# A change to a kernel

A Trainium2 kernel in raw Bass. Each change is traced through the code before it is run; then its result is given, and at the end why.

## The inputs

From the reference program:

~~~python
D_MODEL = 1024
BATCH = 1
SEQ = 256
DEPTH = 2
N_A_LAYERS = DEPTH // 2
N_B_LAYERS = DEPTH - N_A_LAYERS
N_DENSE = (DEPTH + 1) // 2
N_MOE = DEPTH // 2
RMS_EPS = 1e-6
A_HEADS = 4
A_INNER = D_MODEL
A_HEAD_DIM = A_INNER // A_HEADS
A_CONV = 4
A_CHUNK = 64
B_HEADS = 16
B_HEAD_DIM = D_MODEL // B_HEADS
B_KV_GROUPS = 4
B_REP = B_HEADS // B_KV_GROUPS
CMP_LEN = 32
CMP_STRIDE = 16
CMP_HIDDEN = 256
SEL_BLOCK = 64
SEL_TOPN = 16
WINDOW = 512
NSA_Q_BLOCK = 32
FORCED_SCORE = 1e4
FFN_DENSE = 2816
N_EXPERTS = 8
TOP_K = 2
FFN_EXPERT = 3584
FFN_TOKEN_BLOCK = 128
kernel_name = "yoco_mlstm_nsa_moe_block"
_drawn_inputs = setup_inputs
def setup_inputs(seed: int = 0) -> dict:
    key = jax.random.key(seed)
    ks = jax.random.split(key, 24)
    f32 = jnp.float32
    def nrm(k, shape, s):
        return jax.random.normal(k, shape, f32) * s
    D = D_MODEL
    HD = B_HEADS * B_HEAD_DIM
    GD = B_KV_GROUPS * B_HEAD_DIM
    i_bias = nrm(ks[4], (N_A_LAYERS, A_HEADS), 0.1)
    f_bias = jnp.linspace(3.0, 6.0, A_HEADS, dtype=f32)[None, :] + nrm(ks[5], (N_A_LAYERS, A_HEADS), 0.1)
    return {
        "x": nrm(ks[0], (BATCH, SEQ, D), 1.0),
        "norm_mix": 1.0 + nrm(ks[1], (DEPTH, D), 0.02),
        "norm_ffn": 1.0 + nrm(ks[2], (DEPTH, D), 0.02),
        "a_w_in": nrm(ks[3], (N_A_LAYERS, D, 4 * A_INNER + 2 * A_HEADS), D ** -0.5),
        "a_b_gate": jnp.concatenate([i_bias, f_bias], axis=-1),
        "a_conv": nrm(ks[6], (N_A_LAYERS, A_CONV, 2 * A_INNER), A_CONV ** -0.5),
        "a_norm_h": 1.0 + nrm(ks[7], (N_A_LAYERS, A_INNER), 0.02),
        "a_w_out": nrm(ks[8], (N_A_LAYERS, A_INNER, D), A_INNER ** -0.5),
        "norm_kv": 1.0 + nrm(ks[9], (D,), 0.02),
        "b_w_kv": nrm(ks[10], (D, 6 * GD), D ** -0.5),
        "b_cmp_pos": nrm(ks[11], (CMP_LEN, 2, B_HEAD_DIM), 0.02),
        "b_cmp_w1": nrm(ks[12], (2, CMP_LEN * B_HEAD_DIM, CMP_HIDDEN), (CMP_LEN * B_HEAD_DIM) ** -0.5),
        "b_cmp_w2": nrm(ks[13], (2, CMP_HIDDEN, B_HEAD_DIM), CMP_HIDDEN ** -0.5),
        "b_w_q": nrm(ks[14], (N_B_LAYERS, D, HD + 3 * B_HEADS), D ** -0.5),
        "b_b_gate": nrm(ks[15], (N_B_LAYERS, 3 * B_HEADS), 0.02),
        "b_w_out": nrm(ks[16], (N_B_LAYERS, HD, D), HD ** -0.5),
        "f_w_gu": nrm(ks[17], (N_DENSE, D, 2 * FFN_DENSE), D ** -0.5),
        "f_w_down": nrm(ks[18], (N_DENSE, FFN_DENSE, D), FFN_DENSE ** -0.5),
        "m_router": nrm(ks[19], (N_MOE, D, N_EXPERTS), D ** -0.5),
        "m_w_gu": nrm(ks[20], (N_MOE, N_EXPERTS, D, 2 * FFN_EXPERT), D ** -0.5),
        "m_w_down": nrm(ks[21], (N_MOE, N_EXPERTS, FFN_EXPERT, D), FFN_EXPERT ** -0.5),
        "norm_final": 1.0 + nrm(ks[22], (D,), 0.02),
    }
def setup_inputs(seed=0):
    import zlib
    import numpy as np
    out = dict(_drawn_inputs(seed))
    spreads = {}
    factors = {'norm_kv': 2.724, 'b_cmp_pos': 3.321, 'b_b_gate': 5.025, 'norm_final': 2.824}
    for name, (base, spread) in spreads.items():
        noise = np.random.default_rng([zlib.crc32(name.encode()), seed]).standard_normal(out[name].shape)
        drawn = base * np.exp(spread * noise) if base else spread * noise
        out[name] = __import__('jax').numpy.asarray(drawn.astype(out[name].dtype))
    for name, factor in factors.items():
        out[name] = (out[name] * factor).astype(out[name].dtype)
    return out
~~~

## The kernel

This version passes the check below. Parts that the changes do not touch are left out, as marked.

~~~python
import concourse.bass as bass
from concourse import mybir
from contextlib import ExitStack
P = 128
D, T = 1024, 256
NT, KD = T // P, D // P
HA, DA = 4, 256
HB, DB, G, R = 16, 64, 4, 4
NC_, CL, CS = 15, 32, 16
CH = 256
# ... lines 11 to 27 stand in the diff
C_BG = C_BIF + 2
C_POS = C_BG + 48
# ... lines 30 to 33 left out
def trunk(nc, x, packed, wts, moe, norm_ffn1, norm_final, out):
    F32, FR, I32 = mybir.dt.float32, mybir.dt.float32r, mybir.dt.int32
    ALU, ACT, AX = mybir.AluOpType, mybir.ActivationFunctionType, mybir.AxisListType
# ... lines 37 to 39 left out
    def sb(name, shape, dt=F32, at=None):
        size = 4
        for n in shape[1:]:
            size *= n
        if at is None:
# ... lines 45 to 53 stand in the diff
    ht_lo, _ = sb("ht_lo", [P, KD, T], FR)
    at_hi, a0 = sb("at_hi", [P, 22 * T], FR)
    at_lo, _ = sb("at_lo", [P, 22 * T], FR)
    arena_end = edge[0]
    sg, sg_at = sb("sg", [P, NT, 512])
    av, _ = sb("av", [P, NT, 512])
    pk, pk_at = sb("pk", [P, C_END])
    ws_hi, _ = sb("ws_hi", [P, KD, WS], FR)
    ws_lo, _ = sb("ws_lo", [P, KD, WS], FR)
    ident, _ = sb("ident", [P, P])
    tri_mask, tri_at = sb("tri_mask", [P, T])
    small, small_at = sb("small", [P, 512])
    sel_oh, _ = sb("sel_oh", [P, NT, P], FR)
    slot_iota, _ = sb("slot_iota", [P, P])
    rows, _ = sb("rows", [4, 8, T], F32, sg_at)
    o = a0
    qk, _ = sb("qk", [P, 16, T], F32, o); o += 16 * T * 4
    va, _ = sb("va", [P, NT, HA, DA + 1], F32, o); o += NT * HA * (DA + 1) * 4
    og, _ = sb("og", [P, NT, D], F32, o); o += NT * D * 4
    wd, _ = sb("wd", [P, HA, 384], F32, o); o += HA * 384 * 4
    pd, _ = sb("pd", [P, 2, 384], F32, o); o += 2 * 384 * 4
    nsel, _ = sb("nsel", [4, HA, P], F32, o); o += HA * P * 4
    assert o <= arena_end
    o = a0
    kt, _ = sb("kt", [P, 2, G, T], F32, o); o += 2 * G * T * 4
    vv, _ = sb("vv", [P, NT, 2, G * DB], F32, o); o += NT * 2 * G * DB * 4
    qt, _ = sb("qt", [P, 8, T], F32, o); o += 8 * T * 4
    ct_at = o
    ct, _ = sb("ct", [P, 2, G, T], F32, o); o += 2 * G * T * 4
    xf_at = o
    xf, _ = sb("xf", [P, XW], F32, o); o += (XW * 4 + 31) // 32 * 32
    hidt, _ = sb("hidt", [P, 2, 2, G * NC_], F32, o); o += 4 * G * NC_ * 4
    vbd, _ = sb("vbd", [P, G, R * DB], F32, o); o += G * R * DB * 4
    kc, _ = sb("kc", [P, G * NC_], F32, o); o += 64 * 4
    dat, _ = sb("dat", [P, NT, T], F32, o); o += NT * T * 4
    att, _ = sb("att", [P, 2, 2, 32], F32, o); o += 128 * 4
    gat, _ = sb("gat", [P, NT, 48], F32, o); o += 96 * 4
    coef, _ = sb("coef", [P, 2, 32], F32, o); o += 64 * 4
    assert o <= arena_end, (o, arena_end)
    xc_hi, _ = sb("xc_hi", [P, XW], FR, ct_at)
    xc_lo, _ = sb("xc_lo", [P, XW], FR, sg_at)
    hid, _ = sb("hid", [G * NC_, 2, CH], F32, small_at)
    sc, _ = sb("sc", [P, SC, 512], F32, xf_at)
    ptg = [sb("pt_even", [P, 4, R, P], F32, sg_at)[0], sb("pt_odd", [P, 4, R, P], F32, ct_at)[0]]
    pc, _ = sb("pc", [P, HB, 32], F32, small_at)
    hg_hi, _ = sb("hg_hi", [P, NT, D], FR, a0 + 28 * P * 4)
    hg_lo, _ = sb("hg_lo", [P, NT, D], FR, a0 + 22 * T * 4 + 28 * P * 4)
    pct, _ = sb("pct", [P, NT, 512], F32, xn_at)
    rows_g, _ = sb("rows_g", [P, D], F32, xn_at)
    y_hi, _ = sb("y_hi", [P, D], FR, xn_at)
    y_lo, _ = sb("y_lo", [P, D], FR, xn_at + D * 4)
    g1b, _ = sb("g1b", [P, D], F32, sg_at)
    gfb, _ = sb("gfb", [P, D], F32, ht_at)
    dcb, dcb_at = sb("dcb", [P, NT, HB, NC_])
    cval, _ = sb("cval", [P, NT, NC_])
    ones, _ = sb("ones", [P, P])
    tri1, _ = sb("tri1", [P, P])
    tri8, _ = sb("tri8", [P, NE, NE])
    selt, _ = sb("selt", [P, 2 * P], FR)
    gcol, _ = sb("gcol", [P, 1])
    iot, _ = sb("iot", [P, NE])
    tab, _ = sb("tab", [1, 32], I32)
    posj, _ = sb("posj", [P, NT, COLS])
    gatej, _ = sb("gatej", [P, NT, COLS])
    consts, _ = sb("consts", [P, 4])
    stats, _ = sb("stats", [P, 64])
    cmx, _ = sb("cmx", [P, 2, HB])
    big8, _ = sb("big8", [P, 2, NT * NE * NE], F32, dcb_at)
    rt, _ = sb("rt", [P, 16, NT * NE])
    picks, _ = sb("picks", [P, 12, NE], F32, dcb_at)
    pwork, _ = sb("pwork", [P, NT, 8, NE], F32, dcb_at + 12 * NE * 4)
    sgt, _ = sb("sgt", [P, 2, 4 * CAP_B], F32, pk_at)
    avt, _ = sb("avt", [P, 2, 4 * CAP_B], F32, pk_at + 8 * CAP_B * 4)
    fold, _ = sb("fold", [P, CAP_B], F32, tri_at)
    assert edge[0] <= nc.sbuf_usable_end, edge[0]
    B = [ctx.enter_context(nc.psum_tensor(f"bank{i}", [P, 512], F32)) for i in range(8)]
# ... lines 130 to 132 left out
    s_hi, s_lo, s_used, s_hh = sem("hi_ready"), sem("lo_ready"), sem("slot_used"), sem("half_hi_ready")
# ... lines 134 to 141 left out
    s_y, s_xu = sem("y_ready"), sem("x_updated")
# ... lines 143 to 159 left out
    s_cs, s_cb, s_ce, s_cp = sem("cmp_scores"), sem("cmp_biased"), sem("cmp_exp"), sem("cmp_probs")
    s_ct, s_ctc = sem("cmp_transposed"), sem("cmp_t_copied")
# ... lines 162 to 164 left out
    s_aoh, s_aol = sem("att_out_hi"), sem("att_out_lo")
    s_hgx, s_hgh, s_hgl = sem("gained"), sem("gained_hi"), sem("gained_lo")
    s_lg, s_le, s_lex = sem("logits"), sem("logits_shifted"), sem("logits_exp")
    s_selm, s_rank, s_tab = sem("chosen"), sem("ranked"), sem("jobs_ready")
# ... lines 169 to 174 left out
    QK0, V0, O0, WO0 = 0, 8, 12, 16
    FF0, DN0, KV0, W10, Q0, BO0, N0 = 20, 42, 53, 59, 63, 67, 71
# ... lines 177 to 184 stand in the diff
        if t == 0:
            engine.wait_ge(sem_, c + 1)
        else:
            engine.wait_ge(s_used, n + 1)
    def at_job(i, k, per, plus):
        return i * (2 * per) + (k * per + plus)
    block = ctx.enter_context(nc.Block())
    @block.sync
# ... lines 193 to 199 stand in the diff
        sp.dma_start(pk[:], packed).then_inc(s_pk, 16)
# ... lines 201 to 204 left out
        sp.wait_ge(s_tab, 1)
# ... lines 206 to 229 left out
        def step(ins):
            n[0] += 1
            ins.then_inc(s_pc, 1)
            pool.wait_ge(s_pc, n[0])
        step(g.memset(ident[:], 0.0))
        step(g.affine_select(out=ident[:], in_=ident[:], compare_op=ALU.not_equal, fill=1.0, base=0,
                             pattern=[[-1, P]], channel_multiplier=1))
# ... lines 237 to 241 left out
        step(g.affine_select(out=nsel[:], in_=nsel[:], compare_op=ALU.not_equal, fill=-1.0, base=0,
                             pattern=[[-1, HA], [0, P]], channel_multiplier=1))
        step(g.memset(tri_mask[:], 0.0))
        step(g.affine_select(out=tri_mask[:, 0:P], in_=tri_mask[:, 0:P], compare_op=ALU.is_ge, fill=NEG,
                             base=0, pattern=[[1, P]], channel_multiplier=-1))
# ... lines 247 to 270 left out
        step(g.affine_select(out=tri1[:], in_=tri1[:], compare_op=ALU.is_gt, fill=0.0, base=0,
                             pattern=[[1, P]], channel_multiplier=-1))
        step(g.memset(tri8[:], 1.0))
        step(g.affine_select(out=tri8[:], in_=tri8[:], compare_op=ALU.is_gt, fill=0.0, base=0,
                             pattern=[[1, NE], [-1, NE]], channel_multiplier=0))
# ... lines 276 to 287 left out
        for first in (0, CAP_B):
# ... lines 289 to 297 left out
    def _(act):
# ... lines 299 to 308 left out
        def split_half(n, second):
            if not second:
                act.wait_ge(landed[n % RAW], 16 * (n // RAW + 1))
                act.wait_ge(s_used, n - SPLIT + 1)
            w = slice(1024 * second, 1024 * second + 1024)
            a(w_hi[:, n % SPLIT, w], raw[:, n % RAW, w], ACT.Copy).then_inc(s_hi if second else s_hh, 1)
            if second:
                done[0] += 1
# ... lines 317 to 448 left out
        for i in range(4):
# ... lines 450 to 453 left out
            if i == 1:
                act.wait_ge(s_sf, 1)
                a(sc[0:WS, 2, 0:T], B[2][0:WS, 0:T], ACT.Copy).then_inc(s_sfc, 1)
# ... lines 457 to 460 left out
        def cmp_exp(t):
            act.wait_ge(s_cb, t + 1)
# ... lines 463 to 477 stand in the diff
                act.wait_ge(s_av, grp - 1)
# ... lines 479 to 485 stand in the diff
                  B[4 + grp % 2][0:64, :].rearrange("p (k o q) -> p o k q", k=2, o=2)[:, odd, :, :],
# ... lines 487 to 507 stand in the diff
        group_high(2 * G - 1)
# ... lines 509 to 524 left out
        def gathered_high(n, width=P):
            for h in range(2):
                act.wait_ge(s_gt, n + h + 1)
                a(ht_hi[:, 2 * h:2 * h + 2, :].rearrange("p k (o t) -> p (k o) t", o=2)[:, :, 0:width],
                  B[4 + h][:, :].rearrange("p (k t) -> p k t", k=4)[:, :, 0:width], ACT.Copy).then_inc(s_gah, 1)
        gathered_rows(0)
        gathered_high(0)
        def job(i, kind):
            nxt = [TURN]
            def split(m):
                while nxt[0] <= m:
                    n = N0 + nxt[0]
                    act.wait_ge(landed[n % RAW], at_job(i, kind, 16 * JOB_SLOTS // RAW, 16 * (n // RAW + 1)))
                    act.wait_ge(s_used, at_job(i, kind, JOB_SLOTS, n - SPLIT + 1))
                    a(w_hi[:, n % SPLIT, :], raw[:, n % RAW, :], ACT.Copy).then_inc(s_hi, 1)
                    nxt[0] += 1
            def used(s):
                act.wait_ge(s_used, at_job(i, kind, JOB_SLOTS, N0 + s + 1))
            def job_high(c):
                act.wait_ge(s_tp, at_job(i, kind, 7, 11 + c + 1))
                a(at_hi[:, 4 * c * P:(4 * c + 4) * P], B[4 + c % 2][:, :], ACT.Copy).then_inc(s_tph, 1)
            def silu_t(c):
                act.wait_ge(s_tp, at_job(i, kind, 7, 11 + c + 1))
                a(sgt[:, c % 2, :], B[4 + c % 2][:, 0:4 * CAP_B], ACT.Silu).then_inc(s_sgt, 1)
# ... lines 549 to 558 left out
            if kind == 0:
# ... lines 560 to 567 left out
                split(28 + AHEAD)
                job_high(6)
# ... lines 570 to 591 stand in the diff
            gathered_high(at_job(i, kind, 2, 2), P if kind else CAP_B)
            split(JOB_SLOTS - 1 + AHEAD)
# ... lines 594 to 611 left out
    def _(dve):
        v = nc.vector
        done, ch = [0], [0]
        def split_to(m):
# ... lines 616 to 628 stand in the diff
        def step(ins):
            ch[0] += 1
            ins.then_inc(s_dc, 1)
            dve.wait_ge(s_dc, ch[0])
# ... lines 633 to 644 left out
        def residual(stage, banks, last_slot):
            for n, b in enumerate(banks):
                t, half = divmod(n, 2)
# ... lines 648 to 766 left out
        def token_blocks():
            for c in range(2):
# ... lines 769 to 771 left out
                for g in range(G):
                    src = ct[:, c, g, :]
                    blocks = bass.AP(src.tensor, src.offset, [list(src.ap[0]), [2, 16], [CS, NC_]])
# ... lines 775 to 811 left out
        def cmp_bias(t):
            dve.wait_ge(s_cs, 2 * t + 2)
# ... lines 814 to 839 stand in the diff
                dve.wait_ge(s_at, n - SC + 1)
            dst = sc[:, n % SC, 0:2 * lk].rearrange("p (b k) -> p b k", b=2)
            step(v.scalar_tensor_tensor(
                dst, dat[:, t, 0:lk].rearrange("p (o k) -> p o k", o=1).broadcast_to([P, 2, lk]),
                float(2.0 ** (-8.0 * (h + 1) / HB)), B[n % 3][:, 0:2 * lk].rearrange("p (b k) -> p b k", b=2),
# ... lines 845 to 851 stand in the diff
            v.tensor_tensor(coef[:, :, n:n + 1], coef[:, :, n:n + 1],
                            gat[:, t, 3 * h + 1:3 * h + 3].rearrange("p (b o) -> p b o", o=1), ALU.mult).then_inc(s_cf, 1)
            dve.wait_ge(s_cf, n + 1)
# ... lines 855 to 861 stand in the diff
                v.tensor_tensor(ht_lo[dst], B[4 + grp % 2][0:64, :].rearrange("p (k o q) -> p o k q", k=2, o=2)[:, odd, :, :],
                                ht_hi[dst].bitcast(F32), ALU.subtract).then_inc(s_aol, 1)
        dve.wait_ge(s_const, 4)
# ... lines 865 to 884 stand in the diff
        split_to(N0 - 2 + AHEAD)
# ... lines 886 to 893 left out
        def one_hot(j, cap=P):
# ... lines 895 to 901 left out
        L = r[0]
# ... lines 903 to 906 left out
        for t in range(NT):
            mine = L[:, t, :].rearrange("p (e o) -> p e o", o=1).broadcast_to([P, NE, NE])
            other = L[:, t, :].rearrange("p (o e) -> p o e", o=1).broadcast_to([P, NE, NE])
# ... lines 910 to 922 left out
        cnt = r[7][:, 0, :]
# ... lines 924 to 929 left out
        step(v.tensor_tensor(rf[2], rf[2], rf[5], ALU.mult))
        step(v.tensor_reduce(r[4][:, :, 1], r[2], AX.X, ALU.add))
# ... lines 932 to 999 stand in the diff
                v.tensor_tensor(ht_lo[:, 2 * h:2 * h + 2, :].rearrange("p k t -> p (k t)"), B[4 + h][:, :],
                                ht_hi[:, 2 * h:2 * h + 2, :].rearrange("p k t -> p (k t)").bitcast(F32),
                                ALU.subtract).then_inc(s_gal, 1)
        def gathered_low_b(n):
            for h in range(2):
                dve.wait_ge(s_gah, n + h + 1)
                both = ht_hi[:, 2 * h:2 * h + 2, :].rearrange("p k (o t) -> p (k o) t", o=2)
                v.tensor_tensor(both[:, :, CAP_B:P], B[4 + h][:, :].rearrange("p (k t) -> p k t", k=4)[:, :, CAP_B:P],
                                both[:, :, 0:CAP_B].bitcast(F32), ALU.subtract).then_inc(s_gal, 1)
        gathered_low(0)
        split_to(N0 - 1 + TURN)
        def job(i, kind):
            nxt = [TURN]
            def split(m):
# ... lines 1014 to 1020 stand in the diff
                dve.wait_ge(s_tph, at_job(i, kind, 7, 11 + c + 1))
                dst = slice(4 * c * P, (4 * c + 4) * P)
                v.tensor_tensor(at_lo[:, dst], B[4 + c % 2][:, :], at_hi[:, dst].bitcast(F32), ALU.subtract).then_inc(s_tpl, 1)
# ... lines 1024 to 1030 left out
            def low_b(c):
# ... lines 1032 to 1034 left out
                v.tensor_tensor(both[:, :, CAP_B:P], avt[:, c % 2, :].rearrange("p (k t) -> p k t", k=4),
                                both[:, :, 0:CAP_B].bitcast(F32), ALU.subtract).then_inc(s_tpl, 1)
            if kind == 0:
                for c in range(7):
# ... lines 1039 to 1060 stand in the diff
            else:
                one_hot(bass.ds(i * 2 + (kind + 1), 1), P if kind else CAP_B)
# ... lines 1063 to 1066 left out
                gathered_low_b(at_job(i, kind, 2, 2))
# ... lines 1068 to 1074 stand in the diff
            split(JOB_SLOTS - 2 + AHEAD)
            dve.wait_ge(s_gc, at_job(i, kind, 1, 1))
            for h in range(2):
# ... lines 1078 to 1091 stand in the diff
        pairs = dve.value_load(tab[0:1, 0:1], min_val=PAIRS, max_val=PAIRS_MAX)
        with dve.Fori(1, pairs) as i:
# ... lines 1094 to 1101 left out
    def _(pe):
        mm = nc.tensor.matmul
        def mm3(out_, sh, sl, mh, ml, first, last):
            mm(out_, sh, mh, start=first, stop=False)
            mm(out_, sh, ml, start=False, stop=False)
            return mm(out_, sl, mh, start=False, stop=last)
# ... lines 1108 to 1124 left out
        def features(n, bank, fresh=None):
# ... lines 1126 to 1134 left out
        def wide(n, b, banks, kt0, nkt, first, last, sem_, hi=hth, lo=htl, fresh=None):
# ... lines 1136 to 1145 left out
        def down(n, banks, kt0, first, last, hi=hth, lo=htl, fresh=None):
# ... lines 1147 to 1158 left out
        def small_features(bank, fresh=None):
# ... lines 1160 to 1320 left out
        for i in range(1, 4):
# ... lines 1322 to 1326 left out
            if i == 2:
                pe.wait_ge(s_sfc, 1)
                small_tokens(B[2], sc[0:WS, 2, 0:T]).then_inc(s_ng, 1)
        pe.wait_ge(s_kc, 5)
        def cmp_scores(t, odd, pairs):
            for pair in pairs:
# ... lines 1333 to 1339 stand in the diff
                if odd == 0:
                    pe.wait_ge(s_cs, 2 * t + 1)
        def cmp_transpose(t):
            pe.wait_ge(s_cp, t + 1)
            for g in range(G):
                ins = nc.tensor.transpose(B[7][:, g * P:(g + 1) * P],
# ... lines 1346 to 1352 stand in the diff
                pe.wait_ge(s_ab, n - 2)
# ... lines 1354 to 1360 stand in the diff
                pe.wait_ge(s_atc, n - 1)
            for b in range(blocks):
# ... lines 1363 to 1373 stand in the diff
            if j < 2 * (t + 1):
# ... lines 1375 to 1387 left out
        for n in range(2 * HB):
            if n + 3 < 2 * HB:
                head_scores(n + 3)
            if n > R:
# ... lines 1392 to 1405 stand in the diff
                    group_part(2 * G - 1, j)
# ... lines 1407 to 1438 left out
        def gu(s, bank, i, kind):
            n = N0 + s
            pe.wait_ge(s_lo, at_job(i, kind, JOB_SLOTS, n + 1))
            half = s % 2
            for k in range(4):
                kk = 4 * half + k
                hi = ht_hi[:, kk // 2, (kk % 2) * P:(kk % 2) * P + P]
                if kind == 0:
                    lo = ht_lo[:, kk // 2, (kk % 2) * P:(kk % 2) * P + P]
                    ins = mm3(bank[:, :], hi, lo, weights(w_hi, n, 512)[:, k, :], weights(w_lo, n, 512)[:, k, :],
                              kk == 0, kk == 7)
                else:
                    mm(bank[:, :], hi, weights(w_hi, n, 512)[:, k, :], start=kk == 0, stop=False)
                    ins = mm(bank[:, :], hi, weights(w_lo, n, 512)[:, k, :], start=False, stop=kk == 7)
            ins.then_inc(s_used, 1)
        pe.wait_ge(s_hgl, 2)
        gather(2)
# ... lines 1456 to 1462 left out
        def job(i, kind):
# ... lines 1464 to 1470 left out
            def folded_t(c):
# ... lines 1472 to 1475 left out
                for half, src in enumerate((sg, av)):
                    for j in range(4):
                        to = (4 * half + j) * CAP_B
                        ins = mm(B[4 + c % 2][:, to:to + CAP_B], src[:, c % 2, j * P:(j + 1) * P], fold[:],
# ... lines 1480 to 1485 stand in the diff
                    if kind:
# ... lines 1487 to 1492 left out
                else:
# ... lines 1494 to 1501 stand in the diff
                        job_t(6)
# ... lines 1503 to 1519 left out
                pe.wait_ge(s_lo, at_job(i, kind, JOB_SLOTS, n + 1))
                pe.wait_ge(s_tpl, at_job(i, kind, 7, 11 + d // 2 + 1))
                for half in range(2):
                    for k in range(2):
                        kk = 2 * d + k
                        w = slice(half * 512, half * 512 + 512)
                        hi, first, last = at_hi[:, kk * P:(kk + 1) * P], d == 0 and k == 0, d == 13 and k == 1
                        if kind == 0:
                            ins = mm3(B[2 + half][:, :], hi, at_lo[:, kk * P:(kk + 1) * P],
                                      weights(w_hi, n, 1024)[:, k, w], weights(w_lo, n, 1024)[:, k, w], first, last)
                        else:
                            mm(B[2 + half][:, :], hi, weights(w_hi, n, 1024)[:, k, w], start=first, stop=False)
                            ins = mm(B[2 + half][:, :], hi, weights(w_lo, n, 1024)[:, k, w], start=False, stop=last)
                    if d == 13 and half == 0:
                        ins.then_inc(s_y, 1)
                ins.then_inc(s_used, 1)
# ... lines 1536 to 1540 left out
            for n, b in enumerate((1, 7, 5, 2)):
                t, half = divmod(n, 2)
# ... lines 1543 to 1601 left out
    for n, part in enumerate(parts):
# ... lines 1603 to 1605 left out
        for n, part in enumerate(gated(kp(f["m_w_gu"][0, e]), kp(f["m_w_down"][0, e]), FE)):
# ... lines 1607 to 1616 left out
~~~

## The check

Each version is built for the chip and then run in the instruction-level simulator with its race detector on. The run must end, and the outputs must be finite and agree with the reference within bounds. A version can fail by a data race, a semaphore race, a deadlock, NaN or inf, wrong values, a read of memory that it has not written, or a refusal by the build. The simulator fills memory that was never written with NaN and refuses most reads of bytes that still belong to an earlier tile. The race detector takes semaphore waits and drains, with what follows from them, as order. Queue order serves between TensorE's matmuls and transposes, except in the row-tile case below; on another engine it does not order a compute instruction's write after an earlier compute instruction's read, whatever the distance. It also counts as data races, when nothing orders them, two engines on one PSUM bank and 32-partition quadrant, reads included; two matmuls from different row tiles of one tiling mode into one bank and quadrant; and two Pool instructions in which different Q7 cores both read or both write the same 16 partitions, the cores being counted from each operand's start partition. A wait on an engine's compute instruction covers its earlier compute instructions. Most reads of SBUF or PSUM bytes last written under another tensor's name are refused, padding included.

## Change 1, to the kernel above

~~~diff
--- before.py
+++ after.py
@@ -11,17 +11,19 @@
 FD, NE, FE = 2816, 8, 3584
 EPS = 1e-6
 NEG = -1e30
+ORDER = [(t, g) for half in (0, 2) for t in (1, 0) for g in (half, half + 1)]
+FIRST_T = ORDER[0][0]
 SLOT = 2048
-RAW, SPLIT = 7, 3
+RAW, SPLIT = 7, 4
 JOB_SLOTS = 7 * 4 + 14
 PAIRS, PAIRS_MAX = NE // 2, NE // 2 + 4
 CAP_B = 64
 COLS = 2 * PAIRS_MAX + 2
 XW = 2 * 16 * G * NC_ + 12
 XM = G * NC_ + 12
-AHEAD = 2
+AHEAD = 3
 SC = 4
-TURN = 3
+TURN = 4
 C_GAIN = 0
 C_CONV = C_GAIN + 56
 C_BIF = C_CONV + 64
@@ -45,9 +47,9 @@
             at = edge[0]
             edge[0] = (at + size + 31) // 32 * 32
         return nc.alloc_sbuf_tensor_at(name, list(shape), dt, offset=at), at
-    raw, _ = sb("raw", [P, RAW, SLOT])
+    raw, raw_at = sb("raw", [P, RAW, SLOT])
     w_hi, _ = sb("w_hi", [P, SPLIT, SLOT], FR)
-    w_lo, _ = sb("w_lo", [P, SPLIT, SLOT], FR)
+    w_lo, _ = sb("w_lo", [P, RAW, SLOT], FR, raw_at)
     xs, _ = sb("xs", [P, NT, D])
     xn, xn_at = sb("xn", [P, NT, D])
     ht_hi, ht_at = sb("ht_hi", [P, KD, T], FR)
@@ -177,8 +179,13 @@
     def job_slot(e, s):
         return moe[e, s, :, :].rearrange("e p n -> p (e n)")
     def weights(buf, n, b):
-        ring = {id(raw): RAW}.get(id(buf), SPLIT)
+        ring = {id(raw): RAW, id(w_lo): RAW}.get(id(buf), SPLIT)
         return buf[:, n % ring, :].rearrange("p (a b) -> p a b", b=b)
+    def head(n):
+        t, g = ORDER[n // R]
+        return t, R * g + n % R
+    def cmp_tile(i):
+        return FIRST_T if i == 0 else 1 - FIRST_T
     def num_banks(h):
         return (B[4], B[5]) if h == HA - 1 else (B[6], B[7])
     def tile_ready(engine, sem_, c, t, n):
@@ -193,7 +200,7 @@
     def _(sp):
         def load(n, src, base=0, off=0):
             if base or n >= RAW:
-                sp.wait_ge(s_lo, off + n - RAW + 1)
+                sp.wait_ge(s_used, off + n - RAW + 1)
             sp.dma_start(raw[:, n % RAW, :], src).then_inc(landed[n % RAW], 16)
         sp.dma_start(xs[:, 0, :], x[0, 0:P, :]).then_inc(s_x[0], 16)
         sp.dma_start(xs[:, 1, :], x[0, P:T, :]).then_inc(s_x[1], 16)
@@ -463,15 +470,15 @@
             a(pc[:, :, 0:NC_], pc[:, :, 0:NC_], ACT.Exp).then_inc(s_ce, 1)
         def cmp_t(t):
             act.wait_ge(s_ct, t + 1)
-            a(pct[:, t, :], B[7][:, :], ACT.Copy).then_inc(s_ctc, 1)
+            a(pct[:, cmp_tile(t), :], B[7][:, :], ACT.Copy).then_inc(s_ctc, 1)
         def head_exp(n):
-            lk = P * (n // HB + 1)
+            lk = P * (head(n)[0] + 1)
             act.wait_ge(s_ab, n + 1)
             for b in range(2):
                 v = sc[:, n % SC, b * lk:(b + 1) * lk]
                 a(v, v, ACT.Exp, bias=att[:, 0, b, n:n + 1], accum_out=att[:, 1, b, n:n + 1]).then_inc(s_ae, 1)
         def head_t(n):
-            blocks = 2 * (n // HB + 1)
+            blocks = 2 * (head(n)[0] + 1)
             act.wait_ge(s_at, n + 1)
             grp = n // R
             if grp >= 2:
@@ -479,7 +486,7 @@
             a(ptg[grp % 2][:, 0:blocks, n % R, :], B[(3, 6)[n % 2]][:, 0:blocks * P].rearrange("p (b q) -> p b q", b=blocks),
               ACT.Copy).then_inc(s_atc, 1)
         def group_high(grp):
-            t, g = divmod(grp, G)
+            t, g = ORDER[grp]
             act.wait_ge(s_av, grp + 1)
             for odd in range(2):
                 a(ht_hi[64 * odd:64 * odd + 64, 2 * g:2 * g + 2, t * P:(t + 1) * P],
@@ -487,21 +494,21 @@
                   ACT.Copy).then_inc(s_aoh, 1)
         head_exp(0)
         for n in range(2 * HB):
-            first = sc[:, n % SC, 0:P * (n // HB + 1)]
+            first = sc[:, n % SC, 0:P * (head(n)[0] + 1)]
             act.wait_ge(s_cf, n + 1)
             a(first, first, ACT.Copy, scale=coef[:, 0, n:n + 1]).then_inc(s_sca, 1)
             if n + 1 < 2 * HB:
                 head_exp(n + 1)
-            if n in (2, 14):
-                cmp_exp(n // 14)
+            if n in (2, 8):
+                cmp_exp(n // 8)
             if n:
                 head_t(n - 1)
-            if n in (4, 18):
-                cmp_t(n // 18)
+            if n in (4, 12):
+                cmp_t(n // 12)
             if n > 2 * R and n % R == 1:
                 group_high(n // R - 2)
             if n in (24, 26):
-                split_half(BO0 + 2, n == 26)
+                split_half(BO0 + 3, n == 26)
         head_t(2 * HB - 1)
         group_high(2 * G - 2)
         split_to(BO0 + 3)
@@ -570,22 +577,22 @@
                 split(28 + 2 + AHEAD)
             else:
                 for c in range(7):
-                    split(4 * c + 3)
+                    split(4 * c + 4)
                     if c:
                         silu_t(c - 1)
                     used(4 * c + 1)
                     if c >= 2:
                         act.wait_ge(s_tp, at_job(i, kind, 7, 11 + c - 1))
                     a(sg[:, c % 2, :], B[0][:, :], ACT.Copy).then_inc(s_silu, 1)
-                    split(4 * c + 4)
+                    split(4 * c + 5)
                     if c:
                         high_b(c - 1)
-                    split(4 * c + 5)
+                    split(4 * c + 6)
                     used(4 * c + 3)
                     a(av[:, c % 2, :], B[1][:, :], ACT.Copy).then_inc(s_mul, 1)
-                split(28 + 3)
+                split(28 + 4)
                 silu_t(6)
-                split(28 + 4)
+                split(28 + 5)
                 high_b(6)
             gathered_rows(at_job(i, kind, 2, 2))
             split(28 + 4 + AHEAD)
@@ -616,13 +623,13 @@
             while done[0] <= min(m, N0 - 1 + TURN):
                 n = done[0]
                 dve.wait_ge(s_hi, n + 1)
-                v.tensor_tensor(w_lo[:, n % SPLIT, :], raw[:, n % RAW, :], w_hi[:, n % SPLIT, :].bitcast(F32),
+                v.tensor_tensor(w_lo[:, n % RAW, :], raw[:, n % RAW, :], w_hi[:, n % SPLIT, :].bitcast(F32),
                                 ALU.subtract).then_inc(s_lo, 1)
                 done[0] += 1
         def split_half(n, second):
             dve.wait_ge(s_hi if second else s_hh, n + 1 if second else 1)
             w = slice(1024 * second, 1024 * second + 1024)
-            ins = v.tensor_tensor(w_lo[:, n % SPLIT, w], raw[:, n % RAW, w], w_hi[:, n % SPLIT, w].bitcast(F32), ALU.subtract)
+            ins = v.tensor_tensor(w_lo[:, n % RAW, w], raw[:, n % RAW, w], w_hi[:, n % SPLIT, w].bitcast(F32), ALU.subtract)
             if second:
                 ins.then_inc(s_lo, 1)
                 done[0] += 1
@@ -814,26 +821,26 @@
             if t:
                 dve.wait_ge(s_ct, t)
             p = pc[:, :, 0:NC_]
-            step(v.tensor_tensor(p, B[7][:, :].rearrange("p (h n) -> p h n", n=32)[:, :, 0:NC_], dcb[:, t, :, :], ALU.add))
+            step(v.tensor_tensor(p, B[7][:, :].rearrange("p (h n) -> p h n", n=32)[:, :, 0:NC_], dcb[:, cmp_tile(t), :, :], ALU.add))
             step(v.tensor_reduce(cmx[:, 0, :], p, AX.X, ALU.max))
             v.tensor_tensor(p, p, cmx[:, 0, :].rearrange("p (h o) -> p h o", o=1).broadcast_to([P, HB, NC_]),
                             ALU.subtract).then_inc(s_cb, 1)
         def cmp_sums(t):
             dve.wait_ge(s_ce, t + 1)
             p = pc[:, :, 0:NC_]
-            step(v.tensor_tensor(p, p, cval[:, t, :].rearrange("p (o n) -> p o n", o=1).broadcast_to([P, HB, NC_]),
+            step(v.tensor_tensor(p, p, cval[:, cmp_tile(t), :].rearrange("p (o n) -> p o n", o=1).broadcast_to([P, HB, NC_]),
                                  ALU.mult))
             step(v.tensor_reduce(cmx[:, 1, :], p, AX.X, ALU.add))
         def cmp_probs(t):
             p = pc[:, :, 0:NC_]
             step(v.tensor_scalar(cmx[:, 1, :], cmx[:, 1, :], 1e-30, None, ALU.max))
             step(v.reciprocal(cmx[:, 1, :], cmx[:, 1, :]))
-            gv = gat[:, t, :].rearrange("p (h b) -> p h b", b=3)
+            gv = gat[:, cmp_tile(t), :].rearrange("p (h b) -> p h b", b=3)
             step(v.tensor_tensor(cmx[:, 1, :], cmx[:, 1, :], gv[:, :, 0], ALU.mult))
             v.tensor_tensor(p, p, cmx[:, 1, :].rearrange("p (h o) -> p h o", o=1).broadcast_to([P, HB, NC_]),
                             ALU.mult).then_inc(s_cp, 1)
         def head_bias(n):
-            t, h = divmod(n, HB)
+            t, h = head(n)
             lk = P * (t + 1)
             dve.wait_ge(s_as, n + 1)
             if n >= SC:
@@ -845,7 +852,7 @@
                 ALU.mult, ALU.add))
             v.tensor_reduce(att[:, 0, :, n:n + 1], dst, AX.X, ALU.max, negate=True).then_inc(s_ab, 1)
         def head_scale(n):
-            t, h = divmod(n, HB)
+            t, h = head(n)
             lk = P * (t + 1)
             dve.wait_ge(s_ae, 2 * n + 2)
             step(v.reciprocal(coef[:, :, n:n + 1], att[:, 1, :, n:n + 1]))
@@ -855,7 +862,7 @@
             last = sc[:, n % SC, lk:2 * lk]
             v.tensor_scalar(last, last, coef[:, 1, n:n + 1], None, ALU.mult).then_inc(s_scd, 1)
         def group_low(grp):
-            t, g = divmod(grp, G)
+            t, g = ORDER[grp]
             dve.wait_ge(s_aoh, 2 * grp + 2)
             for odd in range(2):
                 dst = (slice(64 * odd, 64 * odd + 64), slice(2 * g, 2 * g + 2), slice(t * P, (t + 1) * P))
@@ -865,20 +872,19 @@
         head_bias(0)
         head_bias(1)
         for n in range(2 * HB):
-            t, h = divmod(n, HB)
             head_scale(n)
             if n + 2 < 2 * HB:
                 head_bias(n + 2)
-            if n in (1, 13):
-                cmp_bias(n // 13)
-            if n in (2, 15):
-                cmp_sums(n // 15)
-            if n in (2, 16):
-                cmp_probs(n // 16)
+            if n in (1, 7):
+                cmp_bias(n // 7)
+            if n in (2, 9):
+                cmp_sums(n // 9)
+            if n in (2, 10):
+                cmp_probs(n // 10)
             if n > 2 * R and n % R == 2:
                 group_low(n // R - 2)
             if n in (25, 27):
-                split_half(BO0 + 2, n == 27)
+                split_half(BO0 + 3, n == 27)
         group_low(2 * G - 2)
         split_to(BO0 + 3)
         group_low(2 * G - 1)
@@ -932,68 +938,80 @@
         step(v.reciprocal(r[4][:, :, 2], r[4][:, :, 1]))
         step(v.tensor_tensor(r[9], r[2], r[4][:, :, 2:3].broadcast_to([P, NT, NE]), ALU.mult))
         v.tensor_copy(gatej[:, :, 0:1], r[9][:, :, 0:1]).then_inc(s_gates, 1)
-        def job_tables():
-            key, order, number, large = r[8][:, 0, :], r[8][:, 1, :], r[10][:, 0, :], r[10][:, 1, :]
-            cap, over, rank = r[11][:, 0, :], r[11][:, 1, :], r[12][:, 0, :]
-            v.memset(posj[:, :, NE:COLS], -1.0).then_inc(s_dc, 1)
-            v.memset(gatej[:, :, NE:COLS], 0.0).then_inc(s_dc, 1)
-            v.memset(rt[:, 14:16, :], 0.0).then_inc(s_dc, 1)
-            v.tensor_copy(key[:, 1:NE], cnt[:, 1:NE]).then_inc(s_dc, 1)
-            ch[0] += 4
-            step(v.memset(key[:, 0:1], -1.0))
+        key, order, number, large = r[8][:, 0, :], r[8][:, 1, :], r[10][:, 0, :], r[10][:, 1, :]
+        cap, over, rank = r[11][:, 0, :], r[11][:, 1, :], r[12][:, 0, :]
+        above, tie = pwork[:, 0, :, :], pwork[:, 1, :, :]
+        early, late = slice(1, NE), slice(NE, NE + 8, 2)
+        def each(row, n):
+            return row.rearrange("p (o e) -> p o e", o=1).broadcast_to([P, n, NE])
+        def ids(first, n):
+            return iot[:, first:first + n].rearrange("p (k o) -> p k o", o=1).broadcast_to([P, n, NE])
+        def spread(table, src, first, n, cols):
+            pick = picks[:, first:first + n, :].rearrange("p (o k) e -> p o k e", o=1).broadcast_to([P, NT, n, NE])
+            work = pwork[:, :, 0:n, :]
+            step(v.tensor_tensor(work, pick, src.rearrange("p t (o e) -> p t o e", o=1)
+                                 .broadcast_to([P, NT, n, NE]), ALU.mult))
+            step(v.tensor_reduce(table[:, :, cols], work, AX.X, ALU.add))
+        def job_tables(part):
             mine = key.rearrange("p (e o) -> p e o", o=1).broadcast_to([P, NE, NE])
             other = key.rearrange("p (o e) -> p o e", o=1).broadcast_to([P, NE, NE])
-            above, tie = pwork[:, 0, :, :], pwork[:, 1, :, :]
-            v.tensor_tensor(above, mine, other, ALU.is_gt).then_inc(s_dc, 1)
-            ch[0] += 1
-            step(v.tensor_tensor(tie, mine, other, ALU.is_equal))
-            step(v.tensor_tensor(tie, tie, tri8[:], ALU.mult))
-            step(v.tensor_tensor(above, above, tie, ALU.add))
-            step(v.tensor_reduce(order, above, AX.X, ALU.add))
-            v.tensor_scalar(large, order, 4.5, None, ALU.is_gt).then_inc(s_dc, 1)
-            v.tensor_scalar(number, order, 2.0, -1.0, ALU.mult, ALU.add).then_inc(s_dc, 1)
-            ch[0] += 2
-            step(v.tensor_scalar(order, order, 0.0, None, ALU.is_equal))
-            step(v.scalar_tensor_tensor(number, large, -7.0, number, ALU.mult, ALU.add))
-            v.tensor_tensor(number, number, order, ALU.add).then_inc(s_dc, 1)
-            ch[0] += 1
-            step(v.tensor_tensor(large, large, order, ALU.add))
-            step(v.tensor_scalar(cap, large, float(P - CAP_B), float(CAP_B), ALU.mult, ALU.add))
-            step(v.tensor_tensor(over, cnt, cap, ALU.is_gt))
-            step(v.tensor_tensor_scan(rank, ones[:, 0:NE], over, 0.0, ALU.mult, ALU.add))
-            def each(row, n):
-                return row.rearrange("p (o e) -> p o e", o=1).broadcast_to([P, n, NE])
-            def ids(first, n):
-                return iot[:, first:first + n].rearrange("p (k o) -> p k o", o=1).broadcast_to([P, n, NE])
-            v.tensor_tensor(picks[:, 0:NE, :], each(number, NE), ids(0, NE), ALU.is_equal).then_inc(s_dc, 1)
-            ch[0] += 1
-            step(v.tensor_tensor(picks[:, NE:12, :], each(rank, 4), ids(1, 4), ALU.is_equal))
-            step(v.tensor_tensor(picks[:, NE:12, :], picks[:, NE:12, :], each(over, 4), ALU.mult))
-            row = rt[:, 14:16, :].rearrange("p a b -> p (a b)")
-            names = pwork.rearrange("p t k e -> p (t k) e")[0:1, 0:12, :]
-            step(v.tensor_tensor(names, picks[0:1, :, :],
-                                 iot[0:1, :].rearrange("p (o e) -> p o e", o=1).broadcast_to([1, 12, NE]), ALU.mult))
-            v.tensor_scalar(row[0:1, 0:1], rank[0:1, NE - 1:NE], float(PAIRS), None, ALU.add).then_inc(s_dc, 1)
-            v.tensor_reduce(row[0:1, 1:1 + NE], names[:, 0:NE, :], AX.X, ALU.add).then_inc(s_dc, 1)
-            ch[0] += 2
-            step(v.tensor_reduce(row[0:1, 1 + NE:1 + NE + 8:2], names[:, NE:12, :], AX.X, ALU.add))
-            v.tensor_copy(tab[0:1, 0:32], row[0:1, 0:32]).then_inc(s_tab, 1)
-            def spread(table, src, first, n, cols):
-                pick = picks[:, first:first + n, :].rearrange("p (o k) e -> p o k e", o=1).broadcast_to([P, NT, n, NE])
-                work = pwork[:, :, 0:n, :]
-                step(v.tensor_tensor(work, pick, src.rearrange("p t (o e) -> p t o e", o=1)
-                                     .broadcast_to([P, NT, n, NE]), ALU.mult))
-                step(v.tensor_reduce(table[:, :, cols], work, AX.X, ALU.add))
-            early, late = slice(1, NE), slice(NE, NE + 8, 2)
-            spread(posj, r[6], 1, NE - 1, early)
-            spread(gatej, r[9], 1, NE - 1, early)
-            spread(gatej, r[9], NE, 4, late)
-            step(v.tensor_tensor(r[6], r[6], cap.rearrange("p (o e) -> p o e", o=1).broadcast_to([P, NT, NE]),
-                                 ALU.subtract))
-            spread(posj, r[6], NE, 4, late)
-            v.tensor_scalar(posj[:, :, early], posj[:, :, early], -1.0, None, ALU.add).then_inc(s_dc, 1)
-            ch[0] += 1
-            step(v.tensor_scalar(posj[:, :, late], posj[:, :, late], -1.0, None, ALU.add))
+            if part == 0:
+                v.memset(posj[:, :, NE:COLS], -1.0).then_inc(s_dc, 1)
+                v.memset(gatej[:, :, NE:COLS], 0.0).then_inc(s_dc, 1)
+                v.memset(rt[:, 14:16, :], 0.0).then_inc(s_dc, 1)
+                v.tensor_copy(key[:, 1:NE], cnt[:, 1:NE]).then_inc(s_dc, 1)
+                ch[0] += 4
+                step(v.memset(key[:, 0:1], -1.0))
+            elif part == 1:
+                v.tensor_tensor(above, mine, other, ALU.is_gt).then_inc(s_dc, 1)
+                ch[0] += 1
+                step(v.tensor_tensor(tie, mine, other, ALU.is_equal))
+                step(v.tensor_tensor(tie, tie, tri8[:], ALU.mult))
+            elif part == 2:
+                step(v.tensor_tensor(above, above, tie, ALU.add))
+                step(v.tensor_reduce(order, above, AX.X, ALU.add))
+            elif part == 3:
+                v.tensor_scalar(large, order, 4.5, None, ALU.is_gt).then_inc(s_dc, 1)
+                v.tensor_scalar(number, order, 2.0, -1.0, ALU.mult, ALU.add).then_inc(s_dc, 1)
+                ch[0] += 2
+                step(v.tensor_scalar(order, order, 0.0, None, ALU.is_equal))
+                step(v.scalar_tensor_tensor(number, large, -7.0, number, ALU.mult, ALU.add))
+            elif part == 4:
+                v.tensor_tensor(number, number, order, ALU.add).then_inc(s_dc, 1)
+                ch[0] += 1
+                step(v.tensor_tensor(large, large, order, ALU.add))
+                step(v.tensor_scalar(cap, large, float(P - CAP_B), float(CAP_B), ALU.mult, ALU.add))
+            elif part == 5:
+                step(v.tensor_tensor(over, cnt, cap, ALU.is_gt))
+                step(v.tensor_tensor_scan(rank, ones[:, 0:NE], over, 0.0, ALU.mult, ALU.add))
+            elif part == 6:
+                v.tensor_tensor(picks[:, 0:NE, :], each(number, NE), ids(0, NE), ALU.is_equal).then_inc(s_dc, 1)
+                ch[0] += 1
+                step(v.tensor_tensor(picks[:, NE:12, :], each(rank, 4), ids(1, 4), ALU.is_equal))
+                step(v.tensor_tensor(picks[:, NE:12, :], picks[:, NE:12, :], each(over, 4), ALU.mult))
+            elif part == 7:
+                row = rt[:, 14:16, :].rearrange("p a b -> p (a b)")
+                names = pwork.rearrange("p t k e -> p (t k) e")[0:1, 0:12, :]
+                step(v.tensor_tensor(names, picks[0:1, :, :],
+                                     iot[0:1, :].rearrange("p (o e) -> p o e", o=1).broadcast_to([1, 12, NE]), ALU.mult))
+                v.tensor_scalar(row[0:1, 0:1], rank[0:1, NE - 1:NE], float(PAIRS), None, ALU.add).then_inc(s_dc, 1)
+                v.tensor_reduce(row[0:1, 1:1 + NE], names[:, 0:NE, :], AX.X, ALU.add).then_inc(s_dc, 1)
+                ch[0] += 2
+                step(v.tensor_reduce(row[0:1, 1 + NE:1 + NE + 8:2], names[:, NE:12, :], AX.X, ALU.add))
+                v.tensor_copy(tab[0:1, 0:32], row[0:1, 0:32]).then_inc(s_tab, 1)
+            elif part == 8:
+                spread(posj, r[6], 1, NE - 1, early)
+                v.tensor_scalar(posj[:, :, early], posj[:, :, early], -1.0, None, ALU.add).then_inc(s_dc, 1)
+                ch[0] += 1
+            elif part == 9:
+                spread(gatej, r[9], 1, NE - 1, early)
+            elif part == 10:
+                spread(gatej, r[9], NE, 4, late)
+                step(v.tensor_tensor(r[6], r[6], cap.rearrange("p (o e) -> p o e", o=1).broadcast_to([P, NT, NE]),
+                                     ALU.subtract))
+            else:
+                spread(posj, r[6], NE, 4, late)
+                step(v.tensor_scalar(posj[:, :, late], posj[:, :, late], -1.0, None, ALU.add))
         def gathered_low(n):
             for h in range(2):
                 dve.wait_ge(s_gah, n + h + 1)
@@ -1014,7 +1032,7 @@
                 while nxt[0] <= m:
                     n = N0 + nxt[0]
                     dve.wait_ge(s_hi, at_job(i, kind, JOB_SLOTS, n + 1))
-                    v.tensor_tensor(w_lo[:, n % SPLIT, :], raw[:, n % RAW, :], w_hi[:, n % SPLIT, :].bitcast(F32),
+                    v.tensor_tensor(w_lo[:, n % RAW, :], raw[:, n % RAW, :], w_hi[:, n % SPLIT, :].bitcast(F32),
                                     ALU.subtract).then_inc(s_lo, 1)
                     nxt[0] += 1
             def job_low(c):
@@ -1039,22 +1057,24 @@
                     split(4 * c + 1 + AHEAD)
                     if c:
                         job_low(c - 1)
+                        if isinstance(i, int):
+                            job_tables(2 * c - 2)
                     split(4 * c + 3 + AHEAD)
                     dve.wait_ge(s_used, at_job(i, kind, JOB_SLOTS, N0 + 4 * c + 4))
                     dve.wait_ge(s_silu, at_job(i, kind, 7, 12 + c + 1))
                     dve.wait_ge(s_tp, at_job(i, kind, 7, 11 + c))
                     v.tensor_tensor(av[:, 0, :], sg[:, 0, :], B[1][:, :], ALU.mult).then_inc(s_mul, 1)
-                    if c == 1 and isinstance(i, int):
-                        job_tables()
+                    if c and isinstance(i, int):
+                        job_tables(2 * c - 1)
             else:
                 for c in range(7):
                     split(4 * c + 2)
                     if c:
                         product_t(c - 1)
-                    split(4 * c + 3)
+                    split(4 * c + 5)
                     if c:
                         low_b(c - 1)
-                    split(4 * c + 5)
+                    split(4 * c + 6)
             dve.wait_ge(s_gs, at_job(i, kind, 1, 1))
             if isinstance(i, int):
                 one_hot(slice(2 * i + kind + 1, 2 * i + kind + 2), P if kind else CAP_B)
@@ -1068,7 +1088,7 @@
             else:
                 split(28 + 2)
                 product_t(6)
-                split(28 + 4)
+                split(28 + 5)
                 low_b(6)
                 split(28 + 4 + AHEAD)
                 gathered_low(at_job(i, kind, 2, 2))
@@ -1078,14 +1098,13 @@
                 dve.wait_ge(s_yh, at_job(i, kind, 2, h + 1))
                 v.scalar_tensor_tensor(y_lo[:, h * 512:(h + 1) * 512], B[2 + h][:, :], gcol[:, 0:1],
                                        y_hi[:, h * 512:(h + 1) * 512].bitcast(F32), ALU.mult, ALU.subtract).then_inc(s_yl, 1)
-            split(JOB_SLOTS - 1 + AHEAD)
             for n, b in enumerate((1, 7, 5, 2)):
                 t, half = divmod(n, 2)
                 dve.wait_ge(s_scat, at_job(i, kind, 4, n + 1))
                 dve.wait_ge(s_xu, at_job(i, kind, 4, 9 + n))
                 xv = xs[:, t, half * 512:(half + 1) * 512]
                 v.tensor_tensor(xv, xv, B[b][:, :], ALU.add).then_inc(s_xu, 1)
-            split(JOB_SLOTS - 1 + TURN)
+                split(JOB_SLOTS + 1 + min(n + 1, TURN - 2))
         job(0, 0)
         job(0, 1)
         dve.wait_ge(s_tab, 1)
@@ -1333,7 +1352,7 @@
                 h = 2 * pair + odd
                 lo = 64 * odd
                 g = h // R
-                ins = mm(B[7][:, h * 32:h * 32 + NC_], qt[lo:lo + 64, pair, t * P:(t + 1) * P],
+                ins = mm(B[7][:, h * 32:h * 32 + NC_], qt[lo:lo + 64, pair, cmp_tile(t) * P:(cmp_tile(t) + 1) * P],
                          kc[lo:lo + 64, g * NC_:(g + 1) * NC_], start=True, stop=True)
             if pairs[-1] == HB // 2 - 1:
                 ins.then_inc(s_cs, 1)
@@ -1346,7 +1365,7 @@
                                           pc[:, g * R:(g + 1) * R, :].rearrange("p h n -> p (h n)"), ident[:])
             ins.then_inc(s_ct, 1)
         def head_scores(n):
-            t, h = divmod(n, HB)
+            t, h = head(n)
             lk = P * (t + 1)
             lo = 64 * (h % 2)
             if n >= 3:
@@ -1354,7 +1373,7 @@
             mm(B[n % 3][:, 0:2 * lk], qt[lo:lo + 64, h // 2, t * P:(t + 1) * P], kt[lo:lo + 64, :, h // R, 0:lk],
                start=True, stop=True).then_inc(s_as, 1)
         def head_transpose(n):
-            blocks = 2 * (n // HB + 1)
+            blocks = 2 * (head(n)[0] + 1)
             pe.wait_ge(s_sca, n + 1)
             pe.wait_ge(s_scd, n + 1)
             if n >= 2:
@@ -1363,11 +1382,10 @@
                 ins = nc.tensor.transpose(B[(3, 6)[n % 2]][:, b * P:(b + 1) * P], sc[:, n % SC, b * P:(b + 1) * P], ident[:])
             ins.then_inc(s_at, 1)
         def group_part(grp, j):
-            t, g = divmod(grp, G)
+            t, g = ORDER[grp]
             if j == 0:
                 pe.wait_ge(s_atc, R * (grp + 1))
-                if g == 0:
-                    pe.wait_ge(s_ctc, t + 1)
+                pe.wait_ge(s_ctc, 1 if t == FIRST_T else 2)
                 if grp >= 2:
                     pe.wait_ge(s_aol, 2 * (grp - 1))
             bank = B[4 + grp % 2]
@@ -1392,14 +1410,14 @@
                 group_part((n - 1) // R - 1, (n - 1) % R)
             if n == 5:
                 pe.wait_ge(s_ctc, 1)
-            if 5 <= n < 13:
-                cmp_scores(1, (n - 5) // 4, range(2 * ((n - 5) % 4), 2 * ((n - 5) % 4) + 2))
+            if n in (5, 6):
+                cmp_scores(1, n - 5, range(HB // 2))
             head_transpose(n)
-            if n in (3, 17):
-                cmp_transpose(n // 17)
+            if n in (3, 11):
+                cmp_transpose(n // 11)
         group_part(2 * G - 2, R - 1)
         for k in range(4):
-            pe.wait_ge(s_aol, 10 + 2 * k)
+            pe.wait_ge(s_aol, 2 * (1 + max(ORDER.index((t, k)) for t in range(NT))))
             down(BO0 + k, (0, 1, 2, 7), 2 * k, k == 0, k == 3)
             if k == 0:
                 for j in range(R):
@@ -1480,6 +1498,8 @@
                                  start=True, stop=True)
                 ins.then_inc(s_tp, 1)
             for c in range(7):
+                if c == 2:
+                    pe.wait_ge(s_xu, at_job(i, kind, 4, 12))
                 if c:
                     pe.wait_ge(s_silu, at_job(i, kind, 7, 12 + c))
                     gu(4 * c, B[0], i, kind)
@@ -1494,8 +1514,6 @@
                     pe.wait_ge(s_xu, at_job(i, kind, 4, 9))
                 gu(4 * c + 2, B[1], i, kind)
                 gu(4 * c + 3, B[1], i, kind)
-                if c == 0:
-                    pe.wait_ge(s_xu, at_job(i, kind, 4, 12))
             for d in range(14):
                 if d == 1:
                     if kind == 0:
~~~

### Trace

1. Hunks in order.
 - Constants: `ORDER` and `FIRST_T` are new, `SPLIT` goes 3 to 4, `AHEAD` 2 to 3, `TURN` 3 to 4.
 - `w_lo` becomes `[P, RAW, SLOT]` placed at `raw_at`, over `raw`; `weights` gives it ring 7.
 - `head` and `cmp_tile` are new index maps. SP `load` waits on `s_used` instead of `s_lo`.
 - ACT and DVE attention use the new order (`sc`, `att`, `coef`, `pct`, `ptg`, `ht_hi`, `ht_lo`). The half split moves to `BO0 + 3`.
 - ACT and DVE kind-1 split points move. DVE subtractions write `w_lo[:, n % RAW]`.
 - `job_tables` is cut into 12 parts. The DVE residual loop gains `split(JOB_SLOTS + 1 + min(n + 1, TURN - 2))`.
 - PE: compressed scores move to n = 5 and 6, `s_ctc` and `s_aol` counts change, and the wait for `s_xu` 12 moves to c == 2.

2. Attention order. `ORDER` is (1,0),(1,1),(0,0),(0,1),(1,2),(1,3),(0,2),(0,3), and `FIRST_T` is 1. Head n = 0 is t 1, h 0; n = 8 is t 0, h 0; n = 31 is t 0, h 15. Each (t, g) occurs once, and `att` and `coef` stay indexed by n, at most 31. Can `down` read an unfinished pair? For k = 0 the largest index is 2, giving `s_aol` 6; k = 1 gives 8, k = 2 gives 14, k = 3 gives 16. Each group adds 2, so those counts cover both tiles.

3. Compressed branch, second tile. PE n = 5 waits `s_ctc` 1, which ACT gives at n = 4. Odd 0 is issued at n = 5 and followed by the wait on `s_cs` 3; odd 1 comes at n = 6, so the two row tiles in bank 7 are separated. DVE `cmp_bias(1)` at n = 7 waits `s_cs` 4 and `s_ct` 1. ACT exponentiates at 8, DVE sums at 9 and scales at 10, PE transposes at 11, ACT copies at 12. Group 2 (t = 0) first runs at PE n = 13 and waits `s_ctc` 2. No cycle shows.

4. `w_lo` over `raw`. Slot n: DMA writes `raw`, ACT reads it into `w_hi` and raises `s_hi`, DVE waits `s_hi`, reads `raw` and writes `w_lo` at the same fp32 addresses elementwise, and PE reads after `s_lo`. Could the next DMA land early? `sp.wait_ge(s_used, off + n - RAW + 1)` requires PE's use of slot n - 7. Names match at each printed read: `raw` was last written by DMA, `w_lo` by DVE. The half split is safe too, as the second half is still `raw` when read.

5. Job boundary, low ring. `JOB_SLOTS` = 7*4 + 14 = 42 and N0 = 71. Slots prepared past a job's end keep the running index: n = 71 + 42 = 113, 113 % 7 = 1. The next job reads slot 0 as `n = N0 + s` = 71, and 71 % 7 = 1. The low ring agrees because 42 is a multiple of 7.

6. Job boundary, high ring. Does 42 also divide by `SPLIT`? With 3 it did. With 4 it leaves 2. ACT writes `w_hi[:, n % SPLIT, :]` with `n = N0 + nxt[0]`:
 - index 42: n = 113, slot 1
 - index 43: n = 114, slot 2
 - index 44: n = 115, slot 3
 - index 45: n = 116, slot 0

 The next job restarts at `nxt = [TURN]` = 4, so these four writes supply its slots 0 to 3. PE `gu` uses `weights(w_hi, n, 512)` with n = 71, 72, 73, 74, which are slots 3, 0, 1, 2. So `gu(0)` reads slot 3 instead of slot 1, `gu(1)` slot 0 instead of 2, `gu(2)` slot 1 instead of 3, and `gu(3)` slot 2 instead of 0. High and low parts then come from different weight pieces: wrong products from job(0, 1) on. Job(0, 0) is right, as its first slots came from the running count 71 to 74.

7. Are those misplaced accesses ordered? At the end of job(0, 0), DVE executes index 44, reading `w_hi` slot 3, only in the residual loop: `split(JOB_SLOTS - 2 + AHEAD)` reaches 43, and `split(JOB_SLOTS + 1 + 1)` at n = 0 reaches 44, after the first `xs` add. In job(0, 1) ACT begins with `split(4)`: n = 75, 75 % 4 = 3, the same slot. Its wait is `s_used` for n - SPLIT + 1 = 72 of the new job, meaning `gu(0)` is done.

8. Does `gu(0)` being done imply DVE's read of index 44? `gu(0)` waits `s_lo` at `at_job(..., 72)`, met by DVE's index 42. DVE's index 44 is two increments later. PE first waits `s_xu` for `9` before `gu(2)`, not before `gu(0)`, by the printed lines. The DMA's `landed` count does not help either: index 4's raw slot (75 % 7 = 5) is refilled after use of the previous job's slot 39. So ACT's write to `w_hi` slot 3 and DVE's read of it have no connecting wait. With an aligned ring, the overwritten piece would be index 42, whose `s_lo` PE had waited for. ACT lines 594 to 611 are left out and could hold a wait, but the splits need none there.

9. A second pair: ACT's write of index 45 to slot 0 against PE `gu(1)` reading slot 0 (72 % 4). `gu(1)` waits only for `s_lo` of index 43. ACT's place for index 45 is in the left-out lines, so this one remains possible. Index 44's ACT write comes at `split(JOB_SLOTS - 1 + AHEAD)` = 44, seemingly ahead of `y_hi`, so `gu(0)` would find piece 44 steadily.

10. Could it hang instead? Kind 1: ACT `split(4c + 4)` needs slot 4c used, which needs index 4c split. ACT `split(4c + 6)` needs slot 4c + 2, whose bank 1 was freed by the previous `av` copy. The residual adds reach `s_xu` 12 before PE's c == 2, needing ACT index 45, which needs the old slot 41 used. Counts progress. Banks 5 and 2 of the residual are not rewritten before c == 2: c = 1 transposes go to bank 4.

11. `job_tables` parts: parts 0 to 11 run in c = 1 to 6 (2c - 2 and 2c - 1). `r[6]` is read by part 8 before part 10 subtracts `cap`. `s_tab` comes in part 7 at c = 4. The unstepped decrement in part 8 is covered by the next `step`. Space shrinks: `w_lo` frees 24 KiB and `w_hi` adds 8 KiB.

12. Weighing: the high ring no longer divides a job's 42 slots. Wrong weights reach the matmuls on every schedule, but the final comparison comes after the run. The detector meets the unordered DVE read and ACT write of `w_hi` slot 3 at the first job turn. The forecast is a data race, with wrong values as the runner-up should left-out waits happen to order those pairs.

Verdict before the run: it fails with a data race (chance of passing: 4 in 100).

### Result

The version failed with a data race.

~~~text
RaceCondition: Single-core race (core 0)
WRITE(w_hi_50) without proper synchronization with prior op READ(w_hi_50) which is PE instruction #3254, but this WRITE is only synchronized with PE instructions through #3241.
Prior Instruction I-9158 :  PE Matmult wait:S[lo_ready]>=114 out=[dt.float32@bank0_set:[[512, 128], [1, 512]]] in=[dt.float32r@w_hi_50_set+6144:[[8192, 128], [1, 512]], dt.float32r@ht_hi_54_set:[[2048, 128], [1, 128]]] start_tensor_calc=True stop_tensor_calc=False tile_size=(128, 128) tile_position=(0, 0) 
Current Instruction I-2538 : ACT Activation wait:S[slot_used]>=112 out=[dt.float32r@w_hi_50_set+6144:[[8192, 128], [1, 2048]]] in=[dt.float32@raw_49_set+6144:[[14336, 128], [1, 2048]], 0, 1, 0] func=ActivationFunctionType.Copy  update:S[hi_ready]++1
Prior Instruction Traceback:
  File
~~~

## Trying a fix

Step 6 has it: 42 % 4 is 2. The Activation waiting `slot_used` 112 writes index 44 (n = 115) at `w_hi` +6144, slot 3. The Matmult waiting `lo_ready` 114 is `gu(0)` of job(0, 1), wrongly reading slot 3. Kind 1 needs its slots shifted by `JOB_SLOTS`.

~~~diff
--- before.py
+++ after.py
@@ -544,5 +544,5 @@
                     act.wait_ge(landed[n % RAW], at_job(i, kind, 16 * JOB_SLOTS // RAW, 16 * (n // RAW + 1)))
                     act.wait_ge(s_used, at_job(i, kind, JOB_SLOTS, n - SPLIT + 1))
-                    a(w_hi[:, n % SPLIT, :], raw[:, n % RAW, :], ACT.Copy).then_inc(s_hi, 1)
+                    a(w_hi[:, (n + kind * JOB_SLOTS) % SPLIT, :], raw[:, n % RAW, :], ACT.Copy).then_inc(s_hi, 1)
                     nxt[0] += 1
             def used(s):
@@ -1033,5 +1033,6 @@
                     n = N0 + nxt[0]
                     dve.wait_ge(s_hi, at_job(i, kind, JOB_SLOTS, n + 1))
-                    v.tensor_tensor(w_lo[:, n % RAW, :], raw[:, n % RAW, :], w_hi[:, n % SPLIT, :].bitcast(F32),
+                    high = w_hi[:, (n + kind * JOB_SLOTS) % SPLIT, :]
+                    v.tensor_tensor(w_lo[:, n % RAW, :], raw[:, n % RAW, :], high.bitcast(F32),
                                     ALU.subtract).then_inc(s_lo, 1)
                     nxt[0] += 1
@@ -1467,5 +1468,5 @@
                               kk == 0, kk == 7)
                 else:
-                    mm(bank[:, :], hi, weights(w_hi, n, 512)[:, k, :], start=kk == 0, stop=False)
+                    mm(bank[:, :], hi, weights(w_hi, n + JOB_SLOTS, 512)[:, k, :], start=kk == 0, stop=False)
                     ins = mm(bank[:, :], hi, weights(w_lo, n, 512)[:, k, :], start=False, stop=kk == 7)
             ins.then_inc(s_used, 1)
@@ -1547,5 +1548,5 @@
                                       weights(w_hi, n, 1024)[:, k, w], weights(w_lo, n, 1024)[:, k, w], first, last)
                         else:
-                            mm(B[2 + half][:, :], hi, weights(w_hi, n, 1024)[:, k, w], start=first, stop=False)
+                            mm(B[2 + half][:, :], hi, weights(w_hi, n + JOB_SLOTS, 1024)[:, k, w], start=first, stop=False)
                             ins = mm(B[2 + half][:, :], hi, weights(w_lo, n, 1024)[:, k, w], start=False, stop=last)
                     if d == 13 and half == 0:
~~~

Kind 1 now starts at (71 + 42) % 4 = 1, where index 42 of kind 0 was put, and its own index 42 lands at 155 % 4 = 3, where the next kind 0 starts, since 84 divides by 4. Every rewrite of a slot then waits for the use of the piece four earlier. No count or space total moves. The risk is a `w_hi` access in a left-out line, or a fault in later jobs that this race hid; both seem less likely than a pass. Chance of passing: 83 in 100.

The patched version passed the check.

The pass confirms that the shift gives producer, subtraction and matmul one slot for each piece across job turns. The patched version was not run on a chip. It cures the fault: it adds no wait and keeps the ring of four, the look-ahead and the low ring over `raw`. Its hunks were run only together, so none is proven needed alone. The printed accesses to `w_hi` inside the jobs show no further place to mend.

## Why change 1 failed

The deciding rule is in the code: writer and reader must name one ring slot for one piece, or the semaphore counts guard the wrong bytes. In the earlier kernel 42 % 3 = 0 protected the same lines. A chip would be harmed: the Trainium skill's architecture page says engines run in parallel and synchronize only through semaphores, and the code feeds the wrong high weights either way.

The trace in hindsight. Step 6's cause was right; the pair forecast was not the one reported.

Step 9 is false: "`gu(0)` would find piece 44 steadily". The message shows that read unordered with piece 44's write, and met before it. Step 12 is false in "meets the unordered DVE read and ACT write": the message names a PE read and an ACT write of slot 3.

Step 9's other pair, index 45 against `gu(1)`, has the reported form, one slot on; no run tested it alone. Nor did one test the pair of steps 7 and 8, which leaned on left-out ACT lines. The patched version lacks that pair: piece 4 goes to 117 % 4 = 1, over piece 42, whose subtraction `gu(0)` awaited. Step 10's bank claim also leaned on left-out lines.

To carry over. When a ring's depth changes and its index restarts per job while pieces are prepared ahead, check for each buffer that the job length divides by the new depth, or that every access carries the job's offset into the slot index, as the patch does. Then compare the writer's slot with the reader's for the first pieces of the next job.
